# A change to a kernel

A Trainium2 kernel in Tile. Each change is traced through the code before it is run; then its result is given, and at the end why.

## The inputs

From the reference program:

~~~python
D_MODEL = 1024
BATCH = 1
SEQ = 1024
DEPTH = 1
CHUNK = 64
HEAD_DIM = 64
RWKV_WIDTH = D_MODEL // 2
RWKV_HEADS = RWKV_WIDTH // HEAD_DIM
SC_WIDTH = D_MODEL // 4
SC_KERNEL = 3
CF_WIDTH = D_MODEL // 4
CF_KERNEL = 31
MIX_WIDTH = RWKV_WIDTH + SC_WIDTH + CF_WIDTH
IN_WIDTH = 3 * RWKV_WIDTH + 3 * SC_WIDTH + 2 * CF_WIDTH
DECAY_RANK = 64
ICLR_RANK = 64
GATE_RANK = 128
FFN_HIDDEN = ((8 * D_MODEL + 3 * 256 - 1) // (3 * 256)) * 256
NORM_EPS = 1e-6
LN_EPS = 1e-5
GN_EPS = 64e-5
kernel_name = "hymba_rwkv7_shortconv_conformer_trunk"
_drawn_inputs = setup_inputs
def setup_inputs(seed: int = 0) -> dict:
    key = jax.random.key(seed)
    ks = iter(jax.random.split(key, 40))
    nrm = lambda shape, s: jax.random.normal(next(ks), shape, jnp.float32) * s
    unif = lambda shape: jax.random.uniform(next(ks), shape, jnp.float32)
    L = DEPTH
    return {
        "x": nrm((BATCH, SEQ, D_MODEL), 1.0),
        "w_in": nrm((L, D_MODEL, IN_WIDTH), D_MODEL ** -0.5),
        "mu_rkv": unif((L, 3 * RWKV_WIDTH)),
        "mu_wag": unif((L, 3, D_MODEL)),
        "w0": nrm((L, RWKV_WIDTH), 0.5),
        "w1": nrm((L, D_MODEL, DECAY_RANK), D_MODEL ** -0.5),
        "w2": nrm((L, DECAY_RANK, RWKV_WIDTH), 0.5 * DECAY_RANK ** -0.5),
        "a0": nrm((L, RWKV_WIDTH), 0.5),
        "a1": nrm((L, D_MODEL, ICLR_RANK), D_MODEL ** -0.5),
        "a2": nrm((L, ICLR_RANK, RWKV_WIDTH), 0.5 * ICLR_RANK ** -0.5),
        "g1": nrm((L, D_MODEL, GATE_RANK), D_MODEL ** -0.5),
        "g2": nrm((L, GATE_RANK, RWKV_WIDTH), GATE_RANK ** -0.5),
        "k_k": 0.85 + nrm((L, RWKV_WIDTH), 0.05),
        "k_a": 1.0 + nrm((L, RWKV_WIDTH), 0.05),
        "r_k": nrm((L, RWKV_HEADS, HEAD_DIM), 0.1),
        "lnx_g": 1.0 + nrm((L, RWKV_WIDTH), 0.05),
        "lnx_b": nrm((L, RWKV_WIDTH), 0.01),
        "sc_conv_w": nrm((L, SC_KERNEL, SC_WIDTH), SC_KERNEL ** -0.5),
        "cf_conv_w": nrm((L, CF_KERNEL, CF_WIDTH), CF_KERNEL ** -0.5),
        "cf_conv_b": nrm((L, CF_WIDTH), 0.01),
        "cf_ln_g": 1.0 + nrm((L, CF_WIDTH), 0.05),
        "cf_ln_b": nrm((L, CF_WIDTH), 0.01),
        "w_o": nrm((L, MIX_WIDTH, D_MODEL), MIX_WIDTH ** -0.5),
        "w_gate": nrm((L, D_MODEL, FFN_HIDDEN), D_MODEL ** -0.5),
        "w_up": nrm((L, D_MODEL, FFN_HIDDEN), D_MODEL ** -0.5),
        "w_down": nrm((L, FFN_HIDDEN, D_MODEL), FFN_HIDDEN ** -0.5),
        "pre_mix_g": 1.0 + nrm((L, D_MODEL), 0.05),
        "post_mix_g": 1.0 + nrm((L, D_MODEL), 0.05),
        "pre_ffn_g": 1.0 + nrm((L, D_MODEL), 0.05),
        "post_ffn_g": 1.0 + nrm((L, D_MODEL), 0.05),
    }
def setup_inputs(seed=0):
    import zlib
    import numpy as np
    out = dict(_drawn_inputs(seed))
    spreads = {}
    factors = {'k_k': 64.0,
     'lnx_b': 21.553,
     'cf_conv_b': 7.924,
     'cf_ln_g': 2.705,
     'cf_ln_b': 22.234,
     'w1': 3.142,
     'w2': 3.128,
     'k_a': 3.255,
     'lnx_g': 4.107}
    for name, (base, spread) in spreads.items():
        noise = np.random.default_rng([zlib.crc32(name.encode()), seed]).standard_normal(out[name].shape)
        drawn = base * np.exp(spread * noise) if base else spread * noise
        out[name] = __import__('jax').numpy.asarray(drawn.astype(out[name].dtype))
    for name, factor in factors.items():
        out[name] = (out[name] * factor).astype(out[name].dtype)
    return out
~~~

## The kernel

This version passes the check below. Parts that the changes do not touch are left out, as marked.

~~~python
import math
from contextlib import ExitStack
import concourse.bass as bass
import concourse.tile as tile
from concourse import mybir
from concourse._compat import with_exitstack
F32 = mybir.dt.float32
F32R = mybir.dt.float32r
AF = mybir.ActivationFunctionType
ALU = mybir.AluOpType
AX = mybir.AxisListType
PSUM = bass.MemoryType.PSUM
DRAM = bass.MemoryType.DRAM
T = 1024
D = 1024
H = 512
NH = T // H
KT = D // 128
HID = 2816
NHID = HID // 128
KAP = math.exp(-0.5)
C_ID, C_TRI, C_BONES, C_CEN, C_LN = 0, 128, 256, 384, 512
C_MSTR, C_MINC, C_MOFF, C_I64, C_TT0, C_BIND, C_BM, C_MSEL = 640, 704, 768, 832, 896, 1152, 1154, 1156
C_N = 1158
FILL = 0.45
WB = 4
LOW = 0
V_MU, V_A0, V_KK, V_KA, V_RK, V_LG, V_LB = 0, 12, 16, 20, 24, 28, 32
V_SC, V_CFW, V_CFB, V_CFG, V_CFLB, V_PRE, V_PREF, V_WAG = 36, 42, 104, 106, 108, 110, 118, 126
V_N = 150
@with_exitstack
def tile_hymba_trunk(ctx, tc, x, w_in, vecs, w_l, w2a, a2, g2, w_o, w_gate, w_up, w_down,
                     gains, consts, out):
    nc = tc.nc
    te, ve, sc, gp, sy = nc.tensor, nc.vector, nc.scalar, nc.gpsimd, nc.sync
    cp = ctx.enter_context(tc.tile_pool(name="const", bufs=1))
    dr = ctx.enter_context(tc.tile_pool(name="scratch", bufs=1, space=DRAM))
    tp = ctx.enter_context(tc.tile_pool(name="acts", bufs=2))
    wp = ctx.enter_context(tc.tile_pool(name="weights", bufs=2))
    mp = ctx.enter_context(tc.tile_pool(name="work", bufs=1))
    sp = ctx.enter_context(tc.tile_pool(name="small", bufs=3))
    pA = ctx.enter_context(tc.tile_pool(name="pA", bufs=2, space=PSUM))
    pB = ctx.enter_context(tc.tile_pool(name="pB", bufs=4, space=PSUM))
    pS = ctx.enter_context(tc.tile_pool(name="pS", bufs=1, space=PSUM))
    cst = cp.tile([128, C_N], F32, name="cst")
    sy.dma_start(out=cst, in_=consts)
    vec = cp.tile([128, V_N], F32, name="vec")
    sy.dma_start(out=vec, in_=vecs)
    neg_half = cp.tile([128, 1], F32, name="neg_half")
    gp.memset(neg_half, -0.5)
    ident = cst[:, C_ID:C_ID + 128]
    def v1(col):
        return vec[:, col:col + 1]
    RING = {"e": 4, "ez": 4, "ld": 5, "am": 3, "AT": 1, "bv": 3, "sh": 2,  "RT": 3, "Vtok": 3, "Lo": 2, "Atok": 2,
            "Td": 1, "Nb": 1, "ZA": 4, "AKB": 2, "KB": 1, "Mg": 1, "yz": 1, "QM": 1, "Ac": 1, "Tc": 1, "tm": 1, "TT": 2}
    def wt(name, tag, shape, dtype=F32):
        return mp.tile(shape, dtype, name=name, tag=tag, bufs=RING[tag])
    ycat = dr.tile([D, T], F32, name="ycat")
    x1d = dr.tile([T, D], F32, name="x1d")
    mixd = [[[dr.tile([128, H], F32, name=f"mix{g}_{p}_{h}") for h in range(NH)] for p in range(4)] for g in range(5)]
    sgd = [dr.tile([H, 512], F32, name=f"sgd{h}") for h in range(NH)]
    def split(raw, hi, lo):
        sc.copy(hi, raw)
        ve.tensor_tensor(out=lo, in0=raw, in1=hi.bitcast(F32), op=ALU.subtract)
    def wsplit(raw, shape):
        hi = wp.tile(shape, F32R, name="whi", tag="whi", bufs=WB)
        lo = wp.tile(shape, F32R, name="wlo", tag="wlo", bufs=WB)
        split(raw, hi, lo)
        return hi, lo
    def weight(src):
        parts = []
        with tc.high_priority():
            for q in range(2):
                raw = wp.tile([128, 4, 128], F32, name="wraw", tag="wraw", bufs=3)
                sy.dma_start(out=raw, in_=src[:, 4 * q:4 * q + 4, :])
                parts.append(wsplit(raw, [128, 4, 128]))
        return parts
    def mm_unit(ps, w, act, stop=True):
        for k in range(KT):
            hi, lo = w[k // 4]
            mm3(ps, hi[:, k % 4, :], lo[:, k % 4, :], act[:, 0, k, :], act[:, 1, k, :], k == 0, stop and k == KT - 1)
            yield 0.65
    def mm3(ps, lhi, llo, rhi, rlo, start, stop):
        te.matmul(ps, lhsT=lhi, rhs=rhi, start=start, stop=False)
        te.matmul(ps, lhsT=lhi, rhs=rlo, start=False, stop=False)
        te.matmul(ps, lhsT=llo, rhs=rhi, start=False, stop=stop)
    def rsqrt_rows(pool, ssq, n, name):
        var = pool.tile([128, 1], F32, name=name + "v", tag="rsv")
        ve.tensor_scalar(out=var, in0=ssq, scalar1=1.0 / n, scalar2=1e-6, op0=ALU.mult, op1=ALU.add)
        rs = pool.tile([128, 1], F32, name=name + "r", tag="rsr")
        gp.tensor_tensor(out=rs, in0=var, in1=neg_half, op=ALU.pow)
        return rs
    def transpose_split(rows, gcol, hi, lo):
        for k in range(KT):
            pt = pB.tile([128, H], F32, name="pt", tag="b")
            for j in range(4):
                te.transpose(pt[:, j * 128:(j + 1) * 128], rows[j][:, k * 128:(k + 1) * 128], ident)
            sc.activation(hi[:, k, :], pt, AF.Copy, scale=v1(gcol + k))
            ve.scalar_tensor_tensor(out=lo[:, k, :], in0=pt, scalar=v1(gcol + k), in1=hi[:, k, :].bitcast(F32),
                                    op0=ALU.mult, op1=ALU.subtract)
    hT = []
    for h in range(NH):
        rows = []
        for j in range(4):
# ... lines 105 to 108 left out
            ssq = sp.tile([128, 1], F32, name="ssq", tag="ssq")
# ... lines 110 to 113 left out
        hh = tp.tile([128, 2, KT, H], F32R, name="hT", tag="T")
        transpose_split(rows, V_PRE, hh[:, 0], hh[:, 1])
        hT.append(hh)
    def t2(name, tag="e", w=H):
        return wt(name, tag, [128, w])
    def yz(name, shape):
        return wt(name, "yz", shape)
    def pb(name):
        return pB.tile([128, H], F32, name=name, tag="b")
    omu = mp.tile([128, 12], F32, name="omu")
    ve.tensor_scalar(out=omu, in0=vec[:, V_MU:V_MU + 12], scalar1=-1.0, scalar2=1.0, op0=ALU.mult, op1=ALU.add)
    oka = mp.tile([128, 4], F32, name="oka")
    ve.tensor_scalar(out=oka, in0=vec[:, V_KA:V_KA + 4], scalar1=-1.0, scalar2=1.0, op0=ALU.mult, op1=ALU.add)
    def unit(w, h, name, box):
        ps = pA.tile([128, H], F32, name=name, tag="a")
        yield from mm_unit(ps, w, hT[h])
        box.append(ps)
    def shift_tile(name, prev, n, tag="sh"):
        t = t2(name, tag, H + n)
        if prev is None:
            gp.memset(t[:, 0:n], 0.0)
        else:
            gp.tensor_copy(out=t[:, 0:n], in_=prev[:, H:H + n])
        return t
    def row_rstd(sqs, rhs, nrhs, scale, eps, name, floor=False, tag="e"):
        pn = pS.tile([128, 4, nrhs], F32, name=name + "p", tag="s")
# ... lines 140 to 143 left out
        va = sp.tile([128, 4, nrhs], F32, name=name + "v", tag="va")
        if floor:
            ve.tensor_scalar(out=va, in0=pn, scalar1=eps, scalar2=None, op0=ALU.max)
        else:
            ve.tensor_scalar(out=va, in0=pn, scalar1=scale, scalar2=eps, op0=ALU.mult, op1=ALU.add)
        rs = sp.tile([128, 4, nrhs], F32, name=name + "r", tag="rs")
        gp.tensor_tensor(out=rs, in0=va, in1=neg_half.unsqueeze(2).to_broadcast([128, 4, nrhs]), op=ALU.pow)
        rx = t2(name + "x", tag)
        gp.tensor_copy(out=rx.rearrange("p (j q c) -> p j q c", j=4, q=nrhs),
                       in_=rs.unsqueeze(3).to_broadcast([128, 4, nrhs, 128 // nrhs]))
        return rx
    def bcast_rows(rx, name):
        pr = pb(name)
        for j in range(4):
            te.transpose(pr[:, j * 128:(j + 1) * 128], rx[:, j * 128:(j + 1) * 128], ident)
        return pr
    cfa = [[None, None], [None, None]]
    def cf_group(i):
        vals = []
        wv = weight(w_in[18 + i])
        for h in range(NH):
            box = []
            yield from unit(wv, h, "pv", box)
            t = t2("cfv", "am")
            sc.copy(t, box[0])
            vals.append(t)
        wg = weight(w_in[20 + i])
        u = None
        for h in range(NH):
            box = []
            yield from unit(wg, h, "pg", box)
            sg = t2("cfs")
            sc.activation(sg, box[0], AF.Sigmoid)
            prev = u
            u = mp.tile([128, H + 30], F32, name="cfu", tag=("ZA", "AKB")[i], bufs=RING[("ZA", "AKB")[i]])
            if prev is None:
                gp.memset(u[:, 0:30], 0.0)
            else:
                gp.tensor_copy(out=u[:, 0:30], in_=prev[:, H:H + 30])
            ve.tensor_tensor(out=u[:, 30:], in0=vals[h], in1=sg, op=ALU.mult)
            taps.append(cf_taps(i, h, u))
    def cf_taps(i, h, u):
        acc = t2("cfa", "ld")
        ve.tensor_scalar(out=acc, in0=u[:, 0:H], scalar1=v1(V_CFW + i * 31), scalar2=v1(V_CFB + i),
                         op0=ALU.mult, op1=ALU.add)
        for q in range(1, 31):
            ve.scalar_tensor_tensor(out=acc, in0=u[:, q:q + H], scalar=v1(V_CFW + i * 31 + q), in1=acc,
                                    op0=ALU.mult, op1=ALU.add)
            yield
        cfa[i][h] = acc
    taps = []
    def tap():
        while taps:
            if next(taps[0], 1) is None:
                return
            taps.pop(0)
    def cf_units():
        for i in range(2):
            yield from cf_group(i)
    def cf_norm(h):
        pm = pb("cfm")
        for i in range(2):
            te.matmul(pm, lhsT=cst[:, C_LN:C_LN + 128], rhs=cfa[i][h], start=(i == 0), stop=(i == 1))
        sqs = []
        for i in range(2):
            xc = cfa[i][h]
            ve.tensor_tensor(out=xc, in0=xc, in1=pm, op=ALU.subtract)
            sq = t2("cfq")
            sc.activation(sq, xc, AF.Square)
            sqs.append(sq)
        pr = bcast_rows(row_rstd(sqs, cst[:, C_LN:C_LN + 2], 2, 1.0, 1e-5, "cfr"), "cfb")
        for i in range(2):
            xc = cfa[i][h]
            ve.tensor_tensor(out=xc, in0=xc, in1=pr, op=ALU.mult)
            z = t2("cfz")
            sc.activation(z, xc, AF.Identity, scale=v1(V_CFG + i), bias=v1(V_CFLB + i))
            s = t2("cfg")
            sc.activation(s, xc, AF.Sigmoid, scale=v1(V_CFG + i), bias=v1(V_CFLB + i))
            gp.tensor_tensor(out=z, in0=z, in1=s, op=ALU.mult)
            sy.dma_start(out=ycat[768 + i * 128:896 + i * 128, h * H:(h + 1) * H], in_=z)
    def lora():
        w2s = wt("w2s", "AT", [65, 512])
        sy.dma_start(out=w2s, in_=w2a)
        a2s = wt("a2s", "Td", [128, 512])
        sy.dma_start(out=a2s[64:128, :], in_=a2)
        g2s = wt("g2s", "Lo", [128, 512])
        sy.dma_start(out=g2s, in_=g2)
        for j in range(2):
            raw = wt("lraw", "yz", [128, KT, 128])
            sy.dma_start(out=raw, in_=w_l[j])
            wb = wt("lwb", "Mg", [128, KT, 128])
            wag = vec[:, V_WAG:V_WAG + 24].rearrange("p (m k) -> p m k", m=3)
            parts = [(0, 0, 64), (1, 64, 128)] if j == 0 else [(2, 0, 128)]
            for m, a, b in parts:
                gp.tensor_tensor(out=wb[:, :, a:b], in0=raw[:, :, a:b],
                                 in1=wag[:, m, :].unsqueeze(2).to_broadcast([128, KT, b - a]), op=ALU.mult)
            wa = raw
            gp.tensor_tensor(out=wa, in0=raw, in1=wb, op=ALU.subtract)
            sh = []
            for src in (wb, wa):
                ws = [wsplit(src[:, 4 * q:4 * q + 4, :], [128, 4, 128]) for q in range(2)]
                for h in range(NH):
                    box = []
                    yield from unit(ws, h, "pl", box)
                    if src is wb:
                        t = shift_tile("lsh", sh[0] if h else None, 1, "ez")
                        sc.copy(t[:, 1:H + 1], box[0])
                        sh.append(t)
                        continue
                    z = t2("lz", "am")
                    ve.tensor_tensor(out=z, in0=box[0], in1=sh[h][:, 0:H], op=ALU.add)
                    if j == 0:
                        zw = wt("zw", "am", [65, H])
                        gp.memset(zw[64:65, :], 1.0)
                        sc.activation(zw[0:64, :], z[0:64, :], AF.Tanh)
                        for q in range(4):
                            pw = pb("pw")
                            te.matmul(pw, lhsT=zw[:, q * 128:(q + 1) * 128], rhs=w2s, start=True, stop=True)
                            o = t2("sgo", "ez")
                            sc.activation(o, pw, AF.Sigmoid)
                            gp.dma_start(out=sgd[h][q * 128:(q + 1) * 128, :], in_=o)
                        for p in range(4):
                            pa_ = pb("pa_")
                            te.matmul(pa_, lhsT=a2s[64:128, p * 128:(p + 1) * 128], rhs=z[64:128, :],
                                      start=True, stop=True)
                            o = t2("ao", "ez")
                            sc.activation(o, pa_, AF.Sigmoid, bias=v1(V_A0 + p))
                            gp.dma_start(out=mixd[3][p][h], in_=o)
                    else:
                        sc.activation(z, z, AF.Sigmoid)
                        for p in range(4):
                            pg = pb("pg")
                            te.matmul(pg, lhsT=g2s[:, p * 128:(p + 1) * 128], rhs=z, start=True, stop=True)
                            o = t2("go", "ez")
                            sc.copy(o, pg)
                            gp.dma_start(out=mixd[4][p][h], in_=o)
    def rkv_units(p):
        for g in (1, 0, 2):
            w = weight(w_in[g * 4 + p])
            prev = None
            col = g * 4 + p
            for h in range(NH):
                box = []
                yield from unit(w, h, "prkv", box)
                raw = shift_tile("prw", prev, 1)
                prev = raw
                sc.copy(raw[:, 1:H + 1], box[0])
                t = t2("pm", "am")
                sc.activation(t, box[0], AF.Copy, scale=omu[:, col:col + 1])
                m = t2("m", "am")
                ve.scalar_tensor_tensor(out=m, in0=raw[:, 0:H], scalar=v1(V_MU + col), in1=t,
                                        op0=ALU.mult, op1=ALU.add)
                gp.dma_start(out=mixd[g][p][h], in_=m)
                yield 0.65
    def sc_units(i):
        cv = []
        w = weight(w_in[14 + i])
        for h in range(NH):
            box = []
            yield from unit(w, h, "psc", box)
            cc = t2("scc", "am")
            sc.copy(cc, box[0])
            cv.append(cc)
        w = weight(w_in[16 + i])
        u = None
        for h in range(NH):
            box = []
            yield from unit(w, h, "psu", box)
            u = shift_tile("scu", u, 2)
            ve.tensor_tensor(out=u[:, 2:H + 2], in0=box[0], in1=cv[h], op=ALU.mult)
            acc = cv[h]
            wc = V_SC + i * 3
            ve.tensor_scalar(out=acc, in0=u[:, 0:H], scalar1=v1(wc), scalar2=None, op0=ALU.mult)
            for q in (1, 2):
                ve.scalar_tensor_tensor(out=acc, in0=u[:, q:q + H], scalar=v1(wc + q), in1=acc,
                                        op0=ALU.mult, op1=ALU.add)
        w = weight(w_in[12 + i])
        for h in range(NH):
            box = []
            yield from unit(w, h, "psb", box)
            ve.tensor_tensor(out=cv[h], in0=box[0], in1=cv[h], op=ALU.mult)
            sy.dma_start(out=ycat[512 + i * 128:640 + i * 128, h * H:(h + 1) * H], in_=cv[h])
# ... lines 326 to 329 left out
    def tt4(j):
        return slice(j * 128, (j + 1) * 128)
    def c64(t):
        return t.rearrange("p (c t) -> p c t", t=64)
    class Unit:
        def __init__(self, p, h):
            self.p, self.h = p, h
            self.pc = slice(p * 128, (p + 1) * 128)
        def ld(self, name, src, tag="ld"):
            t = t2(name, tag)
            sy.dma_start(out=t, in_=src)
            return t
        def s0(self):
            p, h = self.p, self.h
            self.sg = t2("sg", "ld")
            sy.dma_start(out=self.sg.rearrange("p (j c) -> p j c", j=4),
                         in_=sgd[h].rearrange("(j p) c -> p j c", p=128)[:, :, self.pc])
            self.k = self.ld("k", mixd[1][p][h])
            self.a = self.ld("a", mixd[3][p][h])
            self.r = self.ld("r", mixd[0][p][h])
            self.v = self.ld("v", mixd[2][p][h])
        def s1(self):
            p, h = self.p, self.h
            sg, k, a, r, v = self.sg, self.k, self.a, self.r, self.v
            RT = self.RT = t2("RT", "RT")
# ... lines 355 to 360 left out
            E = self.E = sp.tile([128, 8, 65], F32, name="E", tag="E", bufs=1)
# ... lines 362 to 373 left out
            KB = self.KB = wt("KB", "KB", [128, 2, H])
# ... lines 375 to 377 left out
            Pc = self.Pc = sp.tile([128, 8], F32, name="Pc", tag="Pc")
# ... lines 379 to 385 left out
            AT = self.AT = t2("AT", "AT")
# ... lines 387 to 398 left out
        def s2(self):
            AT, KB, RT = self.AT, self.KB, self.RT
            AKB = self.AKB = wt("AKB", "AKB", [128, 2, 4, 2, 64])
# ... lines 402 to 413 left out
            AB = AKB.rearrange("p j c q s -> p (j c) q s")[:, :, 1, :]
# ... lines 415 to 422 left out
            TT = self.TT = wt("TT", "TT", [128, 8, 32])
            gp.tensor_copy(out=TT.rearrange("p a b -> p (a b)"), in_=cst[:, C_TT0:C_TT0 + 256])
            yield 0
            LT = self.LT = wt("LT", "Lo", [128, 2, 4, 64])
# ... lines 427 to 435 left out
            ZA = self.ZA = [wt("ZA", "ZA", [128, 4, 2, 128]) for _ in range(2)]
# ... lines 437 to 459 left out
            yield 0
        def s3(self):
            Mg, TT = self.Mg, self.TT
            tm = wt("tm", "tm", [128, 8, 32])
            for t in range(1, 32):
                ni = t // 4 + 1
                ve.tensor_tensor(out=tm[:, 0:ni, 0:t + 1], in0=TT[:, 0:ni, 0:t + 1],
                                 in1=Mg[:, t, 0:t + 1].unsqueeze(1).to_broadcast([128, ni, t + 1]), op=ALU.mult)
                ve.tensor_reduce(out=TT[:, 0:ni, t:t + 1], in_=tm[:, 0:ni, 0:t + 1], axis=AX.X, op=ALU.add)
                if t % 2 == 0:
                    yield 1.0
            Tc = wt("Tc", "Tc", [128, 8, 32])
            ve.transpose(out=Tc.rearrange("p n (i q) -> p i n q", q=4), in_=TT.rearrange("p a b -> p (a b)"))
            Td = self.Td = wt("Td", "Td", [128, 2, 4, 64])
            gp.tensor_tensor(out=Td.rearrange("p j c (b s) -> p (j c) b s", b=2),
                             in0=Tc.unsqueeze(2).to_broadcast([128, 8, 2, 32]),
                             in1=cst[:, C_MSEL:C_MSEL + 2].unsqueeze(1).unsqueeze(3).to_broadcast([128, 8, 2, 32]),
                             op=ALU.mult)
            yield 3.0
        def apply(self, lhs, rhs, name, group=False):
            res = []
            for jh in range(2):
                ps = pb(name)
                for c in range(8):
                    te.matmul(ps[hs[c % 2], (c // 2) * 128:(c // 2 + 1) * 128],
                              lhsT=lhs(jh, c // 2, hs[c % 2]), rhs=rhs(jh, c // 2, hs[c % 2]),
                              start=not group or c < 2, stop=True, skip_group_check=group)
                res.append(ps.rearrange("p (a b) -> p a b", a=4))
            return res
        def s4(self):
# ... lines 490 to 499 left out
            Z = yz("Z", [128, 2, 4, 128])
# ... lines 501 to 514 left out
            QM = self.QM = wt("QM", "QM", [128, 2, 4, 2, 64])
# ... lines 516 to 543 left out
        def s6(self):
            p, h, QM, Pc, Nb = self.p, self.h, self.QM, self.Pc, self.Nb
            if h == 0:
                S = sp.tile([128, 64], F32, name="S", tag="S", bufs=2)
                gp.memset(S, 0.0)
            else:
                S = state[p]
            pya = pS.tile([128, H], F32, name="pya", tag="ya", bufs=1)
            for c in range(8):
                q = c // 2
                yc = slice(c * 64, (c + 1) * 64)
                ps = pS.tile([128, 64], F32, name="pst", tag="s", bufs=1)
                for jh in range(2):
                    te.matmul(ps[hs[jh], :], lhsT=cst[hs[jh], C_I64:C_I64 + 64], rhs=Nb[hs[jh], q, c % 2, :],
                              start=True, stop=False)
                for jh in range(2):
                    te.matmul(ps[hs[jh], :], lhsT=QM[hs[jh], c % 2, q, 1, :], rhs=S[hs[jh], :],
                              start=False, stop=True)
                Sn = sp.tile([128, 64], F32, name="S", tag="S", bufs=2)
                sc.activation(Sn, ps, AF.Copy, scale=Pc[:, c:c + 1])
                for jh in range(2):
                    te.matmul(pya[hs[jh], yc], lhsT=S[hs[jh], :], rhs=QM[hs[jh], c % 2, q, 0, :],
                              start=True, stop=True)
                S = Sn
                yield 0.65
            state[p] = S
            y = t2("y", "ez")
            ve.tensor_tensor(out=y, in0=pya, in1=self.Yb, op=ALU.add)
            g = self.ld("g", mixd[4][p][h], "ez")
            sq2 = t2("sq2", "ez")
            sc.activation(sq2, y, AF.Square)
            yield 1.3
            rx = row_rstd([sq2], cst[:, C_BIND:C_BIND + 2], 2, 1.0 / 64, 64e-5, "gn", tag="ez")
            yield 3.0
            prs = bcast_rows(rx, "prs")
            ve.tensor_tensor(out=y, in0=y, in1=prs, op=ALU.mult)
            ve.scalar_tensor_tensor(out=y, in0=y, scalar=v1(V_LG + p), in1=self.bv, op0=ALU.mult, op1=ALU.add)
            ve.scalar_tensor_tensor(out=y, in0=y, scalar=v1(V_LB + p), in1=g, op0=ALU.add, op1=ALU.mult)
            sy.dma_start(out=ycat[self.pc, h * H:(h + 1) * H], in_=y)
            yield 0
    def drain(g):
        for _ in g:
            pass
    done = [0]
    def filler_gen():
        for p in range(1, 4):
            yield from rkv_units(p)
            done[0] = p
        for i in range(2):
            yield from sc_units(i)
    def low(g):
        while True:
            with tc.high_priority(offset=-LOW):
                c = next(g, None)
            if c is None:
                return
            yield c
    filler = low(filler_gen())
    debt = [0.0]
    def fill(x):
        debt[0] += x * FILL
        while debt[0] > 0:
            c = next(filler, None)
            if c is None:
                debt[0] = 0.0
                return
            debt[0] -= c
    def need_rkv(p):
        while done[0] < p and next(filler, None) is not None:
            pass
    def weave(*gens):
        live = list(gens)
        while live:
            for g in list(live):
                c = next(g, None)
                if c is None:
                    live.remove(g)
                elif c:
                    fill(c)
    def drain_taps(g):
        for _ in g:
            tap()
    drain_taps(cf_units())
    drain_taps(lora())
    drain_taps(rkv_units(0))
    while taps:
        tap()
    for h in range(NH):
        cf_norm(h)
    units = [Unit(p, h) for p in range(4) for h in range(NH)]
    units[0].s0()
    weave(units[0].s1())
    def chain(*gens):
        for g in gens:
            yield from g
    drain(units[0].s2())
    for n, u in enumerate(units):
        gens = [u.s3()]
        if n:
            gens.append(chain(units[n - 1].s4(), units[n - 1].s6()))
        if n + 1 < len(units):
            nx = units[n + 1]
            need_rkv(nx.p)
            nx.s0()
            gens.append(chain(nx.s1(), nx.s2()))
        weave(*gens)
    weave(chain(units[-1].s4(), units[-1].s6()))
    drain(filler)
    gain = []
    for i, tag in ((0, "QM"), (1, "yz")):
        g = wt("gain", tag, [128, D])
        gp.dma_start(out=g, in_=gains[i:i + 1, :].to_broadcast([128, D]))
        gain.append(g)
    KORD = [4, 5, 6, 7, 0, 1, 2, 3]
    def load_y(h):
        yy = tp.tile([128, 2, KT, H], F32R, name="yT", tag="T")
        for k in KORD:
            raw = wp.tile([128, H], F32, name="wraw", tag="wraw", bufs=3)
            sy.dma_start(out=raw, in_=ycat[k * 128:(k + 1) * 128, h * H:(h + 1) * H])
            split(raw, yy[:, 0, k, :], yy[:, 1, k, :])
        return yy
    WO = ["ld"] * 5 + ["e"] * 4 + ["am"] * 3 + ["RT"] * 3 + ["bv"] * 3 + ["Vtok"] * 3 + ["Lo"] * 2 + ["AT"] + \
        ["Atok"] * 2 + ["ez"] * 4 + ["Td"] + ["sh"] * 2
    wo = {}
    def load_wo(dh):
        for k in KORD:
            raw = wp.tile([128, H], F32, name="wraw", tag="wraw", bufs=3)
            sy.dma_start(out=raw, in_=w_o[k * 128:(k + 1) * 128, dh * H:(dh + 1) * H])
            hi = wt("wohi", WO.pop(0), [128, H], F32R)
            lo = wt("wolo", WO.pop(0), [128, H], F32R)
            split(raw, hi, lo)
            wo[k, dh] = (hi, lo)
    yT = [load_y(0)]
    load_wo(0)
    load_wo(1)
    yT.append(load_y(1))
    hT2 = []
    for h in range(NH):
        rows = []
        for j in range(4):
            t0 = h * H + j * 128
            pms = []
            x1 = wt("x1", "AKB", [128, D])
            ssq = sp.tile([128, 2], F32, name="ssm", tag="ssm")
            pp, tg = ((pA, "a"), (pB, "b"))[j % 2]
            for dh in range(2):
                pm = pp.tile([128, H], F32, name="pmx", tag=tg)
                ds = slice(dh * H, (dh + 1) * H)
                for k in KORD:
                    mm3(pm, yT[h][:, 0, k, j * 128:(j + 1) * 128], yT[h][:, 1, k, j * 128:(j + 1) * 128],
                        wo[k, dh][0], wo[k, dh][1], k == KORD[0], k == KORD[-1])
                sc.activation(x1[:, ds], pm, AF.Square, accum_out=ssq[:, dh:dh + 1])
                pms.append(pm)
            ss = sp.tile([128, 1], F32, name="ss1", tag="ss1")
            ve.tensor_tensor(out=ss, in0=ssq[:, 0:1], in1=ssq[:, 1:2], op=ALU.add)
            rs = rsqrt_rows(sp, ss, D, "mx")
            xt = wt("xt", ("KB", "Mg")[j % 2], [128, D])
            sy.dma_start(out=xt, in_=x[t0:t0 + 128, :])
            for dh in range(2):
                ds = slice(dh * H, (dh + 1) * H)
                ve.scalar_tensor_tensor(out=x1[:, ds], in0=pms[dh], scalar=rs, in1=gain[0][:, ds],
                                        op0=ALU.mult, op1=ALU.mult)
            gp.tensor_tensor(out=x1, in0=x1, in1=xt, op=ALU.add)
            sy.dma_start(out=x1d[t0:t0 + 128, :], in_=x1)
            xs = wt("xs", "ZA", [128, D])
            ss2 = sp.tile([128, 1], F32, name="ss2", tag="ss2")
            sc.activation(xs, x1, AF.Square, accum_out=ss2)
            rs2 = rsqrt_rows(sp, ss2, D, "x1")
            ve.tensor_scalar(out=xs, in0=x1, scalar1=rs2, scalar2=None, op0=ALU.mult)
            rows.append(xs)
        hh = tp.tile([128, 2, KT, H], F32R, name="h2T", tag="T")
        transpose_split(rows, V_PREF, hh[:, 0], hh[:, 1])
        hT2.append(hh)
    ACC = (["ld"] * 5 + ["e"] * 4 + ["ez"] * 4 + ["Lo"] * 2 + ["sh"])
    acc = {}
    for i in range(8):
        for dh in range(2):
            acc[i, dh] = wt("acc", ACC[2 * i + dh], [128, H])
    FT = ["ZA"] * 4 + ["AKB"] * 2 + ["KB", "Mg"]
    XT = ["RT"] * 3 + ["Atok"] * 2 + ["Td", "AT"]
    DW = {"dhi": "bv", "dlo": "Vtok"}
    nf = 0
    for hb in range(NHID // 2):
        fs = []
        for j in range(2):
            wg = weight(w_gate[hb * 2 + j])
            wu = weight(w_up[hb * 2 + j])
            ss = []
            def gate(h):
                pg = pA.tile([128, H], F32, name="pg", tag="a")
                for _ in mm_unit(pg, wg, hT2[h]):
                    pass
                s = wt("s", "am", [128, H])
                sc.activation(s, pg, AF.Sigmoid)
                ve.tensor_tensor(out=s, in0=pg, in1=s, op=ALU.mult)
                ss.append(s)
            def up(h):
                s = ss[h]
                pu = pA.tile([128, H], F32, name="pu", tag="a")
                for _ in mm_unit(pu, wu, hT2[h]):
                    pass
                ve.tensor_tensor(out=s, in0=pu, in1=s, op=ALU.mult)
                f = wt("f", FT[len(fs) + 4 * (hb % 2)], [128, 2, H], F32R)
                split(s, f[:, 0, :], f[:, 1, :])
                fs.append(f)
# ... lines 749 to 756 left out
        for dh in range(2):
            for j in range(2):
                with tc.high_priority():
                    raw = wp.tile([128, H], F32, name="wraw", tag="wraw", bufs=3)
# ... lines 761 to 769 left out
        def down(i, dh):
            h, jj = i // 4, i % 4
            pd = pB.tile([128, H], F32, name="pd", tag="b")
            for j in range(2):
                f = fs[j * 2 + h]
                mm3(pd, f[:, 0, jj * 128:(jj + 1) * 128], f[:, 1, jj * 128:(jj + 1) * 128],
                    wd[j, dh][0], wd[j, dh][1], j == 0, j == 1)
            a = acc[i, dh]
            if hb == 0:
                sc.copy(a, pd)
            else:
                ve.tensor_tensor(out=a, in0=pd, in1=a, op=ALU.add)
# ... lines 782 to 786 left out
        for i in range(8):
            ssq = sp.tile([128, 2], F32, name="ssm", tag="ssm")
# ... lines 789 to 797 left out
            ss = sp.tile([128, 1], F32, name="ss1", tag="ss1")
# ... lines 799 to 826 left out
def kernel(**inputs):
# ... lines 828 to 833 left out
    def cols(a):
        a = np.asarray(a).reshape(-1, a.shape[-1] // 128, 128)
        return a.transpose(2, 0, 1).reshape(128, -1)
    def colblocks(w):
        n = w.shape[1] // 128
        return np.ascontiguousarray(w.reshape(KT, 128, n, 128).transpose(2, 1, 0, 3))
    vecs = np.concatenate(
        [cols(g["mu_rkv"]), cols(g["a0"]), cols(g["k_k"]), cols(g["k_a"]), cols(g["r_k"].reshape(1, 512)),
         cols(g["lnx_g"]), cols(g["lnx_b"]),
         g["sc_conv_w"][0].reshape(3, 2, 128).transpose(2, 1, 0).reshape(128, 6),
         g["cf_conv_w"][0].reshape(31, 2, 128).transpose(2, 1, 0).reshape(128, 62),
         cols(g["cf_conv_b"]), cols(g["cf_ln_g"]), cols(g["cf_ln_b"]), cols(g["pre_mix_g"]), cols(g["pre_ffn_g"]),
# ... lines 846 to 856 left out
    for name, a in feeds:
        a = np.ascontiguousarray(a)
        arrays[f"in_{name}"] = a
        args.append(nc.dram_tensor(f"in_{name}", a.shape, _mybir.dt.from_np(a.dtype), kind="ExternalInput").ap())
    args.append(nc.dram_tensor("out_0", (T, D), F32, kind="ExternalOutput").ap())
# ... lines 862 to 866 left out
~~~

## The check

Each version is built for the chip and then run in the instruction-level simulator with its race detector on. The run must end, and the outputs must be finite and agree with the reference within bounds. A version can fail by a data race, a semaphore race, a deadlock, NaN or inf, wrong values, a read of memory that it has not written, or a refusal by the build. The simulator fills memory that was never written with NaN and refuses most reads of bytes that still belong to an earlier tile. Tile gives a tile its slot at its first write; tiles of one tag take their slots in the order in which the code first writes them, while other ready work may be reordered; a deadlock over slots is found when the kernel is built.

## Change 1, to the kernel above

~~~diff
--- before.py
+++ after.py
@@ -1,5 +1,5 @@
 import math
-from contextlib import ExitStack
+from contextlib import ExitStack, nullcontext
 import concourse.bass as bass
 import concourse.tile as tile
 from concourse import mybir
@@ -22,7 +22,7 @@
 C_ID, C_TRI, C_BONES, C_CEN, C_LN = 0, 128, 256, 384, 512
 C_MSTR, C_MINC, C_MOFF, C_I64, C_TT0, C_BIND, C_BM, C_MSEL = 640, 704, 768, 832, 896, 1152, 1154, 1156
 C_N = 1158
-FILL = 0.45
+RATES = [1.5, 0.8, 0.5, 0.5, 0.5, 0.5, 0.5, 0.5, 0.5, 1.5]
 WB = 4
 LOW = 0
 V_MU, V_A0, V_KK, V_KA, V_RK, V_LG, V_LB = 0, 12, 16, 20, 24, 28, 32
@@ -43,9 +43,9 @@
     pB = ctx.enter_context(tc.tile_pool(name="pB", bufs=4, space=PSUM))
     pS = ctx.enter_context(tc.tile_pool(name="pS", bufs=1, space=PSUM))
     cst = cp.tile([128, C_N], F32, name="cst")
-    sy.dma_start(out=cst, in_=consts)
+    gp.dma_start(out=cst, in_=consts)
     vec = cp.tile([128, V_N], F32, name="vec")
-    sy.dma_start(out=vec, in_=vecs)
+    gp.dma_start(out=vec, in_=vecs)
     neg_half = cp.tile([128, 1], F32, name="neg_half")
     gp.memset(neg_half, -0.5)
     ident = cst[:, C_ID:C_ID + 128]
@@ -67,9 +67,9 @@
         lo = wp.tile(shape, F32R, name="wlo", tag="wlo", bufs=WB)
         split(raw, hi, lo)
         return hi, lo
-    def weight(src):
+    def weight(src, ahead=True):
         parts = []
-        with tc.high_priority():
+        with tc.high_priority() if ahead else nullcontext():
             for q in range(2):
                 raw = wp.tile([128, 4, 128], F32, name="wraw", tag="wraw", bufs=3)
                 sy.dma_start(out=raw, in_=src[:, 4 * q:4 * q + 4, :])
@@ -160,7 +160,7 @@
     cfa = [[None, None], [None, None]]
     def cf_group(i):
         vals = []
-        wv = weight(w_in[18 + i])
+        wv = weight(w_in[18 + i], i > 0)
         for h in range(NH):
             box = []
             yield from unit(wv, h, "pv", box)
@@ -183,7 +183,7 @@
             ve.tensor_tensor(out=u[:, 30:], in0=vals[h], in1=sg, op=ALU.mult)
             taps.append(cf_taps(i, h, u))
     def cf_taps(i, h, u):
-        acc = t2("cfa", "ld")
+        acc = t2("cfa", ("Vtok", "bv")[i])
         ve.tensor_scalar(out=acc, in0=u[:, 0:H], scalar1=v1(V_CFW + i * 31), scalar2=v1(V_CFB + i),
                          op0=ALU.mult, op1=ALU.add)
         for q in range(1, 31):
@@ -200,6 +200,10 @@
     def cf_units():
         for i in range(2):
             yield from cf_group(i)
+    def cf_norms():
+        for h in range(NH):
+            cf_norm(h)
+            yield 2.0
     def cf_norm(h):
         pm = pb("cfm")
         for i in range(2):
@@ -221,62 +225,63 @@
             sc.activation(s, xc, AF.Sigmoid, scale=v1(V_CFG + i), bias=v1(V_CFLB + i))
             gp.tensor_tensor(out=z, in0=z, in1=s, op=ALU.mult)
             sy.dma_start(out=ycat[768 + i * 128:896 + i * 128, h * H:(h + 1) * H], in_=z)
-    def lora():
-        w2s = wt("w2s", "AT", [65, 512])
-        sy.dma_start(out=w2s, in_=w2a)
-        a2s = wt("a2s", "Td", [128, 512])
-        sy.dma_start(out=a2s[64:128, :], in_=a2)
-        g2s = wt("g2s", "Lo", [128, 512])
-        sy.dma_start(out=g2s, in_=g2)
-        for j in range(2):
-            raw = wt("lraw", "yz", [128, KT, 128])
-            sy.dma_start(out=raw, in_=w_l[j])
-            wb = wt("lwb", "Mg", [128, KT, 128])
-            wag = vec[:, V_WAG:V_WAG + 24].rearrange("p (m k) -> p m k", m=3)
-            parts = [(0, 0, 64), (1, 64, 128)] if j == 0 else [(2, 0, 128)]
-            for m, a, b in parts:
-                gp.tensor_tensor(out=wb[:, :, a:b], in0=raw[:, :, a:b],
-                                 in1=wag[:, m, :].unsqueeze(2).to_broadcast([128, KT, b - a]), op=ALU.mult)
-            wa = raw
-            gp.tensor_tensor(out=wa, in0=raw, in1=wb, op=ALU.subtract)
-            sh = []
-            for src in (wb, wa):
-                ws = [wsplit(src[:, 4 * q:4 * q + 4, :], [128, 4, 128]) for q in range(2)]
-                for h in range(NH):
-                    box = []
-                    yield from unit(ws, h, "pl", box)
-                    if src is wb:
-                        t = shift_tile("lsh", sh[0] if h else None, 1, "ez")
-                        sc.copy(t[:, 1:H + 1], box[0])
-                        sh.append(t)
-                        continue
-                    z = t2("lz", "am")
-                    ve.tensor_tensor(out=z, in0=box[0], in1=sh[h][:, 0:H], op=ALU.add)
-                    if j == 0:
-                        zw = wt("zw", "am", [65, H])
-                        gp.memset(zw[64:65, :], 1.0)
-                        sc.activation(zw[0:64, :], z[0:64, :], AF.Tanh)
-                        for q in range(4):
-                            pw = pb("pw")
-                            te.matmul(pw, lhsT=zw[:, q * 128:(q + 1) * 128], rhs=w2s, start=True, stop=True)
-                            o = t2("sgo", "ez")
-                            sc.activation(o, pw, AF.Sigmoid)
-                            gp.dma_start(out=sgd[h][q * 128:(q + 1) * 128, :], in_=o)
-                        for p in range(4):
-                            pa_ = pb("pa_")
-                            te.matmul(pa_, lhsT=a2s[64:128, p * 128:(p + 1) * 128], rhs=z[64:128, :],
-                                      start=True, stop=True)
-                            o = t2("ao", "ez")
-                            sc.activation(o, pa_, AF.Sigmoid, bias=v1(V_A0 + p))
-                            gp.dma_start(out=mixd[3][p][h], in_=o)
-                    else:
-                        sc.activation(z, z, AF.Sigmoid)
-                        for p in range(4):
-                            pg = pb("pg")
-                            te.matmul(pg, lhsT=g2s[:, p * 128:(p + 1) * 128], rhs=z, start=True, stop=True)
-                            o = t2("go", "ez")
-                            sc.copy(o, pg)
-                            gp.dma_start(out=mixd[4][p][h], in_=o)
+    def lora(j):
+        if j == 0:
+            w2s = wt("w2s", "AT", [65, 512])
+            sy.dma_start(out=w2s, in_=w2a)
+            a2s = wt("a2s", "Td", [128, 512])
+            sy.dma_start(out=a2s[64:128, :], in_=a2)
+        else:
+            g2s = wt("g2s", "Nb", [128, 512])
+            sy.dma_start(out=g2s, in_=g2)
+        raw = wt("lraw", "yz", [128, KT, 128])
+        sy.dma_start(out=raw, in_=w_l[j])
+        wb = wt("lwb", "QM", [128, KT, 128])
+        wag = vec[:, V_WAG:V_WAG + 24].rearrange("p (m k) -> p m k", m=3)
+        parts = [(0, 0, 64), (1, 64, 128)] if j == 0 else [(2, 0, 128)]
+        for m, a, b in parts:
+            gp.tensor_tensor(out=wb[:, :, a:b], in0=raw[:, :, a:b],
+                             in1=wag[:, m, :].unsqueeze(2).to_broadcast([128, KT, b - a]), op=ALU.mult)
+        wa = raw
+        gp.tensor_tensor(out=wa, in0=raw, in1=wb, op=ALU.subtract)
+        sh = []
+        for src in (wb, wa):
+            ws = [wsplit(src[:, 4 * q:4 * q + 4, :], [128, 4, 128]) for q in range(2)]
+            for h in range(NH):
+                box = []
+                yield from unit(ws, h, "pl", box)
+                if src is wb:
+                    t = shift_tile("lsh", sh[0] if h else None, 1, "ez")
+                    sc.copy(t[:, 1:H + 1], box[0])
+                    sh.append(t)
+                    continue
+                z = t2("lz", "am")
+                ve.tensor_tensor(out=z, in0=box[0], in1=sh[h][:, 0:H], op=ALU.add)
+                if j == 0:
+                    zw = wt("zw", "am", [65, H])
+                    gp.memset(zw[64:65, :], 1.0)
+                    sc.activation(zw[0:64, :], z[0:64, :], AF.Tanh)
+                    for q in range(4):
+                        pw = pb("pw")
+                        te.matmul(pw, lhsT=zw[:, q * 128:(q + 1) * 128], rhs=w2s, start=True, stop=True)
+                        o = t2("sgo", "ez")
+                        sc.activation(o, pw, AF.Sigmoid)
+                        gp.dma_start(out=sgd[h][q * 128:(q + 1) * 128, :], in_=o)
+                    for p in range(4):
+                        pa_ = pb("pa_")
+                        te.matmul(pa_, lhsT=a2s[64:128, p * 128:(p + 1) * 128], rhs=z[64:128, :],
+                                  start=True, stop=True)
+                        o = t2("ao", "ez")
+                        sc.activation(o, pa_, AF.Sigmoid, bias=v1(V_A0 + p))
+                        gp.dma_start(out=mixd[3][p][h], in_=o)
+                else:
+                    sc.activation(z, z, AF.Sigmoid)
+                    for p in range(4):
+                        pg = pb("pg")
+                        te.matmul(pg, lhsT=g2s[:, p * 128:(p + 1) * 128], rhs=z, start=True, stop=True)
+                        o = t2("go", "ez")
+                        sc.copy(o, pg)
+                        gp.dma_start(out=mixd[4][p][h], in_=o)
     def rkv_units(p):
         for g in (1, 0, 2):
             w = weight(w_in[g * 4 + p])
@@ -581,27 +586,99 @@
             ve.scalar_tensor_tensor(out=y, in0=y, scalar=v1(V_LB + p), in1=g, op0=ALU.add, op1=ALU.mult)
             sy.dma_start(out=ycat[self.pc, h * H:(h + 1) * H], in_=y)
             yield 0
+    gain = []
+    def load_gain(i, tag):
+        g = wt("gain", tag, [128, D])
+        gp.dma_start(out=g, in_=gains[i:i + 1, :].to_broadcast([128, D]))
+        gain.append(g)
+    KORD = [4, 5, 6, 7, 0, 1, 2, 3]
+    yT = []
+    def load_y(h, ks):
+        if len(yT) == h:
+            yT.append(tp.tile([128, 2, KT, H], F32R, name="yT", tag="T"))
+        for k in ks:
+            raw = wp.tile([128, H], F32, name="wraw", tag="wraw", bufs=3)
+            sy.dma_start(out=raw, in_=ycat[k * 128:(k + 1) * 128, h * H:(h + 1) * H])
+            split(raw, yT[h][:, 0, k, :], yT[h][:, 1, k, :])
+            yield 0.3
+    WO = ["ld"] * 5 + ["e"] * 4 + ["am"] * 3 + ["RT"] * 2 + ["bv"] * 2 + ["Vtok"] * 2 + ["Lo"] * 1 + ["AT"] + \
+        ["Atok"] * 1 + ["sh", "Td", "RT", "bv", "Vtok", "Lo", "Atok", "w", "KB"]
+    wo = {}
+    def load_wo(dh):
+        for k in KORD:
+            raw = wp.tile([128, H], F32, name="wraw", tag="wraw", bufs=3)
+            sy.dma_start(out=raw, in_=w_o[k * 128:(k + 1) * 128, dh * H:(dh + 1) * H])
+            tg = WO.pop(0)
+            if tg == "w":
+                hi, lo = wsplit(raw, [128, H])
+            elif tg == "KB":
+                hl = wt("wohl", tg, [128, 2, H], F32R)
+                hi, lo = hl[:, 0, :], hl[:, 1, :]
+                split(raw, hi, lo)
+            else:
+                hi = wt("wohi", tg, [128, H], F32R)
+                lo = wt("wolo", WO.pop(0), [128, H], F32R)
+                split(raw, hi, lo)
+            wo[k, dh] = (hi, lo)
+            yield 0.3
+    hT2 = []
+    def out_half(h):
+        rows = []
+        for j in range(4):
+            t0 = h * H + j * 128
+            pms = []
+            x1 = wt("x1", "AKB", [128, D])
+            ssq = sp.tile([128, 2], F32, name="ssm", tag="ssm")
+            pp, tg = ((pA, "a"), (pB, "b"))[j % 2]
+            for dh in range(2):
+                pm = pp.tile([128, H], F32, name="pmx", tag=tg)
+                ds = slice(dh * H, (dh + 1) * H)
+                for k in KORD:
+                    mm3(pm, yT[h][:, 0, k, j * 128:(j + 1) * 128], yT[h][:, 1, k, j * 128:(j + 1) * 128],
+                        wo[k, dh][0], wo[k, dh][1], k == KORD[0], k == KORD[-1])
+                    yield 0.65
+                sc.activation(x1[:, ds], pm, AF.Square, accum_out=ssq[:, dh:dh + 1])
+                pms.append(pm)
+            ss = sp.tile([128, 1], F32, name="ss1", tag="ss1")
+            ve.tensor_tensor(out=ss, in0=ssq[:, 0:1], in1=ssq[:, 1:2], op=ALU.add)
+            rs = rsqrt_rows(sp, ss, D, "mx")
+            xt = wt("xt", ("QM", "yz")[j % 2], [128, D])
+            sy.dma_start(out=xt, in_=x[t0:t0 + 128, :])
+            for dh in range(2):
+                ds = slice(dh * H, (dh + 1) * H)
+                ve.scalar_tensor_tensor(out=x1[:, ds], in0=pms[dh], scalar=rs, in1=gain[0][:, ds],
+                                        op0=ALU.mult, op1=ALU.mult)
+            gp.tensor_tensor(out=x1, in0=x1, in1=xt, op=ALU.add)
+            sy.dma_start(out=x1d[t0:t0 + 128, :], in_=x1)
+            xs = wt("xs", "ZA", [128, D])
+            ss2 = sp.tile([128, 1], F32, name="ss2", tag="ss2")
+            sc.activation(xs, x1, AF.Square, accum_out=ss2)
+            rs2 = rsqrt_rows(sp, ss2, D, "x1")
+            ve.tensor_scalar(out=xs, in0=x1, scalar1=rs2, scalar2=None, op0=ALU.mult)
+            rows.append(xs)
+        hh = tp.tile([128, 2, KT, H], F32R, name="h2T", tag="T")
+        transpose_split(rows, V_PREF, hh[:, 0], hh[:, 1])
+        hT2.append(hh)
+    def out_load():
+        load_gain(0, "Mg")
+        yield from load_y(0, KORD[:-1])
+        yield from load_wo(0)
     def drain(g):
         for _ in g:
             pass
     done = [0]
     def filler_gen():
+        yield from lora(1)
         for p in range(1, 4):
             yield from rkv_units(p)
             done[0] = p
         for i in range(2):
             yield from sc_units(i)
-    def low(g):
-        while True:
-            with tc.high_priority(offset=-LOW):
-                c = next(g, None)
-            if c is None:
-                return
-            yield c
-    filler = low(filler_gen())
+    filler = filler_gen()
+    rate = [0.0]
     debt = [0.0]
     def fill(x):
-        debt[0] += x * FILL
+        debt[0] += x * rate[0]
         while debt[0] > 0:
             c = next(filler, None)
             if c is None:
@@ -623,21 +700,20 @@
     def drain_taps(g):
         for _ in g:
             tap()
-    drain_taps(cf_units())
-    drain_taps(lora())
-    drain_taps(rkv_units(0))
-    while taps:
-        tap()
-    for h in range(NH):
-        cf_norm(h)
-    units = [Unit(p, h) for p in range(4) for h in range(NH)]
-    units[0].s0()
-    weave(units[0].s1())
     def chain(*gens):
         for g in gens:
             yield from g
-    drain(units[0].s2())
+    drain_taps(cf_units())
+    drain_taps(lora(0))
+    drain_taps(rkv_units(0))
+    units = [Unit(p, h) for p in range(4) for h in range(NH)]
+    units[0].s0()
+    while taps:
+        tap()
+    rate[0] = RATES[0]
+    weave(chain(units[0].s1(), cf_norms(), units[0].s2()))
     for n, u in enumerate(units):
+        rate[0] = RATES[n + 1]
         gens = [u.s3()]
         if n:
             gens.append(chain(units[n - 1].s4(), units[n - 1].s6()))
@@ -646,80 +722,24 @@
             need_rkv(nx.p)
             nx.s0()
             gens.append(chain(nx.s1(), nx.s2()))
+        else:
+            filler = chain(filler, out_load())
         weave(*gens)
+    drain(filler)
+    drain(load_wo(1))
+    rate[0] = RATES[9]
+    filler = chain(load_y(0, KORD[-1:]), out_half(0))
     weave(chain(units[-1].s4(), units[-1].s6()))
     drain(filler)
-    gain = []
-    for i, tag in ((0, "QM"), (1, "yz")):
-        g = wt("gain", tag, [128, D])
-        gp.dma_start(out=g, in_=gains[i:i + 1, :].to_broadcast([128, D]))
-        gain.append(g)
-    KORD = [4, 5, 6, 7, 0, 1, 2, 3]
-    def load_y(h):
-        yy = tp.tile([128, 2, KT, H], F32R, name="yT", tag="T")
-        for k in KORD:
-            raw = wp.tile([128, H], F32, name="wraw", tag="wraw", bufs=3)
-            sy.dma_start(out=raw, in_=ycat[k * 128:(k + 1) * 128, h * H:(h + 1) * H])
-            split(raw, yy[:, 0, k, :], yy[:, 1, k, :])
-        return yy
-    WO = ["ld"] * 5 + ["e"] * 4 + ["am"] * 3 + ["RT"] * 3 + ["bv"] * 3 + ["Vtok"] * 3 + ["Lo"] * 2 + ["AT"] + \
-        ["Atok"] * 2 + ["ez"] * 4 + ["Td"] + ["sh"] * 2
-    wo = {}
-    def load_wo(dh):
-        for k in KORD:
-            raw = wp.tile([128, H], F32, name="wraw", tag="wraw", bufs=3)
-            sy.dma_start(out=raw, in_=w_o[k * 128:(k + 1) * 128, dh * H:(dh + 1) * H])
-            hi = wt("wohi", WO.pop(0), [128, H], F32R)
-            lo = wt("wolo", WO.pop(0), [128, H], F32R)
-            split(raw, hi, lo)
-            wo[k, dh] = (hi, lo)
-    yT = [load_y(0)]
-    load_wo(0)
-    load_wo(1)
-    yT.append(load_y(1))
-    hT2 = []
-    for h in range(NH):
-        rows = []
-        for j in range(4):
-            t0 = h * H + j * 128
-            pms = []
-            x1 = wt("x1", "AKB", [128, D])
-            ssq = sp.tile([128, 2], F32, name="ssm", tag="ssm")
-            pp, tg = ((pA, "a"), (pB, "b"))[j % 2]
-            for dh in range(2):
-                pm = pp.tile([128, H], F32, name="pmx", tag=tg)
-                ds = slice(dh * H, (dh + 1) * H)
-                for k in KORD:
-                    mm3(pm, yT[h][:, 0, k, j * 128:(j + 1) * 128], yT[h][:, 1, k, j * 128:(j + 1) * 128],
-                        wo[k, dh][0], wo[k, dh][1], k == KORD[0], k == KORD[-1])
-                sc.activation(x1[:, ds], pm, AF.Square, accum_out=ssq[:, dh:dh + 1])
-                pms.append(pm)
-            ss = sp.tile([128, 1], F32, name="ss1", tag="ss1")
-            ve.tensor_tensor(out=ss, in0=ssq[:, 0:1], in1=ssq[:, 1:2], op=ALU.add)
-            rs = rsqrt_rows(sp, ss, D, "mx")
-            xt = wt("xt", ("KB", "Mg")[j % 2], [128, D])
-            sy.dma_start(out=xt, in_=x[t0:t0 + 128, :])
-            for dh in range(2):
-                ds = slice(dh * H, (dh + 1) * H)
-                ve.scalar_tensor_tensor(out=x1[:, ds], in0=pms[dh], scalar=rs, in1=gain[0][:, ds],
-                                        op0=ALU.mult, op1=ALU.mult)
-            gp.tensor_tensor(out=x1, in0=x1, in1=xt, op=ALU.add)
-            sy.dma_start(out=x1d[t0:t0 + 128, :], in_=x1)
-            xs = wt("xs", "ZA", [128, D])
-            ss2 = sp.tile([128, 1], F32, name="ss2", tag="ss2")
-            sc.activation(xs, x1, AF.Square, accum_out=ss2)
-            rs2 = rsqrt_rows(sp, ss2, D, "x1")
-            ve.tensor_scalar(out=xs, in0=x1, scalar1=rs2, scalar2=None, op0=ALU.mult)
-            rows.append(xs)
-        hh = tp.tile([128, 2, KT, H], F32R, name="h2T", tag="T")
-        transpose_split(rows, V_PREF, hh[:, 0], hh[:, 1])
-        hT2.append(hh)
+    drain(load_y(1, KORD))
+    drain(out_half(1))
+    load_gain(1, "KB")
     ACC = (["ld"] * 5 + ["e"] * 4 + ["ez"] * 4 + ["Lo"] * 2 + ["sh"])
     acc = {}
     for i in range(8):
         for dh in range(2):
             acc[i, dh] = wt("acc", ACC[2 * i + dh], [128, H])
-    FT = ["ZA"] * 4 + ["AKB"] * 2 + ["KB", "Mg"]
+    FT = ["ZA"] * 4 + ["AKB"] * 2 + ["QM", "yz"]
     XT = ["RT"] * 3 + ["Atok"] * 2 + ["Td", "AT"]
     DW = {"dhi": "bv", "dlo": "Vtok"}
     nf = 0
~~~

### Trace

1. Hunks in order.
- Import of `nullcontext`; `FILL` becomes the ten-entry `RATES`.
- `cst` and `vec` load from `gp` instead of `sy`.
- `weight` gains `ahead`; the first `cf_group` weight loses high priority.
- `cfa` moves from tag `ld` to `Vtok`/`bv`.
- `cf_norms` is a new generator.
- `lora` takes `j`: `g2s` goes `Lo`→`Nb`, `lwb` goes `Mg`→`QM`.
- `load_gain`, `load_y`, `load_wo`, `out_half` and `out_load` become functions or generators. The `WO` list changes, `xt` moves to `QM`/`yz`, gains to `Mg` and `KB`.
- `lora(1)` joins the filler; `low` goes.
- The driver runs `cf_norms` inside the first weave, `out_load` in weave n=7, and `out_half(0)` under the last unit's `s4`/`s6`.
- `FT` ends with `QM`, `yz`.

2. Python level. `filler = chain(filler, out_load())` evaluates the old generator before rebinding, and `fill` and `need_rkv` read the same closure variable. `RATES[n + 1]` reaches index 8 at n=7, and `RATES[9]` exists. `low` used offset `-LOW` = 0. `load_y(0, ...)` appends on the first call (`len(yT) == 0`); the second call finds length 1 and reuses the tile.

3. `WO` count. 5 ld + 4 e + 3 am + 2 RT + 2 bv = 16, exactly the eight pairs of `load_wo(0)`. `load_wo(1)` pops Vtok,Vtok / Lo,AT / Atok,sh / Td,RT / bv,Vtok / Lo,Atok / w / KB: eight trips, 14 entries, 30 in all. Per tag, ld 5, e 4, am 3, RT 3, bv 3, Vtok 3, Lo 2, Atok 2, AT 1, Td 1, sh 1, KB 1 never exceed `RING`. `w` takes one whi and one wlo of four; [128, 512] equals [128, 4, 128] in size.

4. `cfa` in `Vtok`/`bv`. Two accumulators sit in each ring of three until `cf_norms`, which follows `s1` of unit 0. Can `s1` starve? The normal overlap of units n-1, n, n+1 with a ring of three fits one `bv` per unit, so unit 0 takes the third slot. The allocations in `s1` are partly left out. The taps finish before the weave (`while taps: tap()`), so all four `cfa` entries exist when `cf_norm` reads them.

5. `cf_norms` uses `e`: two `sq`, then `rx`, then `z`/`s` pairs. `sq` is freed by the `row_rstd` matmuls, so two free slots carry it. Its work waits on no later tile of `s2`, so leftover `e` tiles of `s1` would have to number three to block it.

6. `lora(1)` order. Does `s6` of unit 0 read `mixd[4]` before it is written, or does `s4` meet `QM`/`yz`/`Nb` in the wrong order? At n=1, `nx` is unit 2 with p=1, and `need_rkv(1)` runs the filler until `done[0] = 1`, which lies beyond `lora(1)`. Unit 0's `s4` and `s6` enter the weave only after that. `g2s`, `raw` and `wb` are allocated at the first filler step, and nothing in `lora(1)` reads a unit's tile, so their slots return. The DRAM writes precede the reads in code, and Tile orders them.

7. `lora(0)`: `zw[64:65]` memset, `a2s[64:128]` and the matmul slices are as before. `wb` is [128, 8, 128] = 1024 words; `QM` is 2·4·2·64 = 1024. `g2s` has 512 columns in `Nb`, whose slot is sized to the largest tile of its tag. No space grows from this.

8. `yT` and tag `T` (2 slots). Write order: hT0, hT1, yT0, h2T0, yT1, h2T1. yT0 follows the last `sc_units` use of a slot, h2T0 takes the other old hT slot, yT1 follows yT0's last matmul in `out_half(0)`, and h2T1 follows yT1's matmuls. At most two are live at any point.

9. What `load_y(0, KORD[:-1])` reads: k=4,5 from `sc_units`, drained earlier in the same chain; k=6,7 from `cf_norms`; k=0,1,2 at h=0 from units 0, 2, 4, whose `s6` ran by n=5. k=3 at h=0 comes from unit 6, whose `s6` is emitted in the n=7 weave, and `KORD[-1:]` is loaded after that. `load_y(1, KORD)` follows unit 7. Every byte has a writer earlier in code.

10. Slot cycle question: do wo tiles, which live until `out_half(1)`, block a later allocation of unit 7? `load_wo(0)` takes all `e`, `ld`, `am` before unit 7's `s4`/`s6`. The printed part of `s6` uses only `ez` (`y`, `g`, `sq2`, `rx` via `tag="ez"`), and `ez` was taken out of `WO`. Printed `s4` uses `yz` and `QM`, neither in `WO`. The rest of `s4` is left out (490-499, 501-514, 516-543). A tile there under a claimed tag would deadlock; no printed line shows one.

11. Waits in the other direction: the third `bv` waits for unit 7's `s6`, through `in1=self.bv`. That `split` holds one of three `wraw` slots, and two keep moving, so k=3 of yT0 still loads. Unit 7's `s6` needs no wo tile. The chain ends there.

12. `xt` in `QM`: if it were first written before unit 7's `QM`, a cycle would arise, since `xt` is freed after `pms[1]`, which needs the `bv` wo tile. The first `xt` comes after 0.3 + 16·0.65 = 10.7 of filler cost, i.e. about 7.1 of yields at rate 1.5. Unit 7's `QM` is allocated about midway in `s4`. The yields before it are left out; 7.1 there would be large beside `s6`'s whole 8·0.65 + 1.3 + 3.0 = 9.5.

13. PSUM `b`: j=1 holds two of four while waiting on wo; `apply` needs two at once, and `prs` one. j=3 starts at about 31.5 of filler cost, 21 of yields, so `s4` would need more than 11 for even one j=3 tile to precede `prs`, and that still leaves a slot. Banks: pA 2 + pB 4 + `s` + `ya` = 8, unchanged.

14. Tail. gain[0] in `Mg` waits for unit 7's `s3`, which is in the same weave and does not read it. gain[1] in `KB` follows `wohl`, whose last reader is `out_half(1)`. `FT` uses `QM`/`yz` after the `xt` tiles die. x1 in `AKB` and xs in `ZA` follow unit 7's tiles, freed by its `s4`. The tail's own tags are partly left out; printed `XT` and `ACC` avoid `KB`.

15. Engines: `gp.dma_start` of constants is plain; the Trainium skill's DMA page permits SWDGE loads. GpSimd touches no PSUM in the new code. ScalarE `Square` from PSUM with accumulation is moved text.

16. Weighing: no fault is certain on the printed lines. The riskiest access is `xt` in `QM` under unit 7's `s4`, closed by the 10.7 of filler that must run first; next is the early claim of all `e` slots, closed for the printed part by `tag="ez"` in `s6`. The remaining doubt is a slot deadlock in the unseen part of `s4`. The forecast is a pass.

Verdict before the run: it passes the check (chance of passing: 77 in 100).

### Result

The version passed the check.

## Why change 1 passed

A near version deadlocked:

~~~text
DeadlockException: Deadlock detected!
Tile xt_6817 (needed by I-6818, InstDMACopy from kernel.py::639) is waiting for a slot of tag 'KB' of pool 'work' (bufs=1); all of that tag's slots are held by xt_6570.
Tile xt_6891 (needed by I-6892, InstDMACopy from kernel.py::639) is waiting for a slot of tag 'Mg' of pool 'work' (bufs=1); all of that tag's slots are held by xt_6723.
Tile QM_6056 (needed by I-6075, InstTensorTensor from kernel.py::531) is waiting for a slot of tag 'QM' (without tag= or offset=, a tile's tag is its name) of pool 'work' (bufs=1); all of that tag's slots are held by gain_5995.
[cut]
~~~

From that version to this one (the hunks that bear on the fault; 3 others are left out):

~~~diff
--- before.py
+++ after.py
@@ -588,9 +588,8 @@
             yield 0
     gain = []
-    def load_gains():
-        for i, tag in ((0, "QM"), (1, "yz")):
-            g = wt("gain", tag, [128, D])
-            gp.dma_start(out=g, in_=gains[i:i + 1, :].to_broadcast([128, D]))
-            gain.append(g)
+    def load_gain(i, tag):
+        g = wt("gain", tag, [128, D])
+        gp.dma_start(out=g, in_=gains[i:i + 1, :].to_broadcast([128, D]))
+        gain.append(g)
     KORD = [4, 5, 6, 7, 0, 1, 2, 3]
     yT = []
@@ -604,5 +603,5 @@
             yield 0.3
     WO = ["ld"] * 5 + ["e"] * 4 + ["am"] * 3 + ["RT"] * 2 + ["bv"] * 2 + ["Vtok"] * 2 + ["Lo"] * 1 + ["AT"] + \
-        ["Atok"] * 1 + ["sh"] * 2 + ["ez"] * 4 + ["Td"] + ["Nb"] + ["RT", "bv", "Vtok", "Lo", "Atok"]
+        ["Atok"] * 1 + ["sh", "Td", "RT", "bv", "Vtok", "Lo", "Atok", "w", "KB"]
     wo = {}
     def load_wo(dh):
@@ -636,5 +643,5 @@
             ve.tensor_tensor(out=ss, in0=ssq[:, 0:1], in1=ssq[:, 1:2], op=ALU.add)
             rs = rsqrt_rows(sp, ss, D, "mx")
-            xt = wt("xt", ("KB", "Mg")[j % 2], [128, D])
+            xt = wt("xt", ("QM", "yz")[j % 2], [128, D])
             sy.dma_start(out=xt, in_=x[t0:t0 + 128, :])
             for dh in range(2):
@@ -654,8 +661,7 @@
         hT2.append(hh)
     def out_load():
-        load_gains()
+        load_gain(0, "Mg")
         yield from load_y(0, KORD[:-1])
         yield from load_wo(0)
-        yield from load_wo(1)
     def drain(g):
         for _ in g:
@@ -727,4 +734,5 @@
     drain(load_y(1, KORD))
     drain(out_half(1))
+    load_gain(1, "KB")
     ACC = (["ld"] * 5 + ["e"] * 4 + ["ez"] * 4 + ["Lo"] * 2 + ["sh"])
     acc = {}
~~~

The easiest place to break is a tile that lives until the output projection ends and is first written before unit 7's s4 in a one-slot tag that s4 still needs. Rule, from the check's statement: a slot is taken at first write, and a tag's tiles are first written in code order.

The near version called `load_gains()` from `out_load`, in the weave that runs `u.s3()` for unit 7. The message shows the effect: `QM_6056` waits on tag 'QM', held by `gain_5995`. That gain[0] is read by every j of both halves. The message does not say whether `QM_6056` is unit 6's or unit 7's, and the weave runs s4 of unit 6 too. Either way `out_half(1)` needs `ycat` of unit 7, which needs its own `QM` after unit 6's, so the slot can never come free. The 'KB' and 'Mg' waits (`xt_6817`, `xt_6891`) are likely downstream: `xt_6570` and `xt_6723` retire only when they are added into `x1`, which needs the `pm` sums and so every `wo` tile and every block of `yT[0]`.

This version writes gain[0] with `load_gain(0, "Mg")`; the printed reader of `Mg` is s3, which needs no gain. gain[1] waits for `load_gain(1, "KB")` after `out_half(1)`. `xt` moved to `QM`/`yz`; in code order its first write comes after two full `pm` sums, although the load itself does not read them.

The near `WO` also gave all four `ez` and `Nb` to wo tiles, which live until `out_half(1)`, while unit 7's s6 uses `ez`. That is likely a second cycle; the shown message does not name it.

On a chip. No chip run of this version is shown, and a pass in the simulator leaves that open.

The trace in hindsight. Step 14 decided it: gain[0] in `Mg` follows s3, and gain[1] in `KB` comes after the last `wohl` reader. Step 10 rightly noted that `ez` left `WO`. The counts recompute: 16 and 14 entries, 10.7 and 7.1, 9.5, 31.5 and 21. 

Step 11's "two keep moving" is unsupported: the `Td`, `Vtok`, `Lo` and `Atok` entries of `load_wo(1)` likely wait on unit 7 as well, but their readers are left out. Only its ending, that unit 7 needs no wo tile, is needed.

Steps 4, 5, 10 and 12 lean on left-out parts; "about midway in s4" is a guess. The pass settles those slot-deadlock doubts for this build.

To carry over. When a tail stage is moved to overlap the last unit, check for each long-lived tile whether its tag is one that unit has yet to write, and whether the tile's last reader depends on that unit's output.
